# A change to a kernel

A Trainium2 kernel in raw Bass. Each change is traced through the code before it is run; then its result is given, and at the end why.

## The inputs

From the reference program:

~~~python
D_MODEL = 1024
BATCH = 1
SEQ = 512
DEPTH = 1
CHUNK = 64
Q_BLOCK = 128
NORM_EPS = 1e-6
MLA_HEADS = 8
MLA_Q_RANK = 384
MLA_KV_RANK = 256
MLA_NOPE = 64
MLA_ROPE = 32
MLA_QK_DIM = MLA_NOPE + MLA_ROPE
MLA_V = 64
ROPE_THETA = 10000.0
FOX_HEADS = 8
FOX_HEAD_DIM = 64
FOX_WIDTH = FOX_HEADS * FOX_HEAD_DIM
SSM_HEADS = 16
SSM_HEAD_DIM = 64
SSM_INNER = SSM_HEADS * SSM_HEAD_DIM
SSM_GROUPS = 2
SSM_STATE = 128
SSM_CONV = 4
SSM_XBC = SSM_INNER + 2 * SSM_GROUPS * SSM_STATE
D_FF = 2816
FFN_CONV = 3
N_BRANCH = 3
MLA_OUT = MLA_HEADS * MLA_V
MLA_IN = MLA_Q_RANK + MLA_KV_RANK + MLA_ROPE
FOX_IN = 3 * FOX_WIDTH + FOX_HEADS
SSM_IN = SSM_INNER + SSM_XBC + SSM_HEADS
GATE_IN = N_BRANCH * D_MODEL
D_IN = MLA_IN + FOX_IN + SSM_IN + GATE_IN
PLE_DIM = 256
BRANCH_WIDTH = D_MODEL // 2
N_BRANCH_2 = 4
SG_BLOCK = 128
SG_GROUPS = 4
SG_WIDTH = BRANCH_WIDTH
GLA_HEADS = 4
GLA_DK = 64
GLA_DV = BRANCH_WIDTH // GLA_HEADS
GLA_RANK = 16
GLA_TAU = 16.0
ATT_HEADS = 8
ATT_BAND = 9
def setup_inputs(seed=0):
    out = dict(first_inputs(seed))
    for name, value in second_inputs(seed + 1).items():
        if name != "x":
            out[name + "_2"] = value
    return out
def setup_inputs(seed=0):
    import zlib
    import numpy as np
    out = dict(_drawn_inputs(seed))
    spreads = {}
    factors = {'norm_mix_g': 3.041,
     'b_gate': 8.0,
     'mla_q_norm_g': 8.0,
     'mla_kv_norm_g': 8.0,
     'mla_q_gain': 8.0,
     'mla_k_gain': 8.0,
     'fox_q_gain': 8.0,
     'fox_k_gain': 8.0,
     'ssm_conv_b': 22.78,
     'ssm_D': 180.979,
     'ssm_norm_g': 20.242,
     'norm_ffn_g': 3.566,
     'ffn_conv_b': 7.219,
     'sg_ln_g_2': 42.073,
     'sg_ln_b_2': 172.765,
     'gla_b_a_2': 5.881,
     'gla_norm_g_2': 37.459,
     'conv_dw_b_2': 19.132,
     'conv_ln_g_2': 145.233,
     'conv_ln_b_2': 200.0,
     'b_gate_2': 29.6,
     'norm3_g_2': 200.0,
     'b_ple_gate_2': 200.0,
     'norm1_g_2': 2.783,
     'sg_b_2': 29.363,
     'gla_w_a2_2': 3.502,
     'att_rel_bias_2': 24.466,
     'norm2_g_2': 8.0,
     'p_2': 8.0,
     'w_ple_gate_2': 8.0,
     'w_ple_2': 8.0}
    for name, (base, spread) in spreads.items():
        noise = np.random.default_rng([zlib.crc32(name.encode()), seed]).standard_normal(out[name].shape)
        drawn = base * np.exp(spread * noise) if base else spread * noise
        out[name] = __import__('jax').numpy.asarray(drawn.astype(out[name].dtype))
    for name, factor in factors.items():
        out[name] = (out[name] * factor).astype(out[name].dtype)
    return out
~~~

## The kernel

This version passes the check below. Parts that the changes do not touch are left out, as marked.

~~~python
from contextlib import ExitStack
import numpy as np
import concourse.bass as bass
from concourse import mybir
F32 = mybir.dt.float32
F32R = mybir.dt.float32r
I32 = mybir.dt.int32
ALU = mybir.AluOpType
ACT = mybir.ActivationFunctionType
AX = mybir.AxisListType.X
P = 128
EPS = 1e-6
# ... lines 13 to 17 left out
def build(nc, A, out):
    S, DM = A["x"].shape[1:]
    NT = S // P
    KT = DM // P
    ROPE = 32
    NOPE = 64
    DQ = NOPE + ROPE
    HEADS = 8
    HD = 64
    SH = A["ssm_D"].shape[1]
    QR = A["mla_w_uq"].shape[1]
    KVR = A["mla_w_ukv"].shape[1]
    DFF = A["ffn_w_down"].shape[1]
    FT = DFF // P
    FA = FT // 2 + 1
    RING = 3
# ... lines 34 to 39 stand in the diff
            return ctx.enter_context(nc.sbuf_tensor(name, shape, dt))
# ... lines 41 to 46 stand in the diff
        with ExitStack() as again:
            WL = again.enter_context(nc.sbuf_tensor("WL", [P, RING, SLAB], F32R))
        W = sb("W", [P, RING, SLAB])
# ... lines 50 to 54 left out
        ident = sb("ident", [P, P])
        ones = sb("ones", [P, P])
        mask = sb("mask", [P, S])
        tri = sb("tri", [P, P])
        stat = sb("stat", [P, 64])
        stat2 = sb("stat2", [P, 64])
# ... lines 61 to 70 left out
        hb = sb("hb", [P, 8])
# ... lines 72 to 77 left out
        def at(off, *shape, area=None):
            n = int(np.prod(shape))
            v = (arena if area is None else area)[:, off:off + n]
            if len(shape) == 1:
                return v
            names = "abcd"[:len(shape)]
            return v.rearrange(f"p ({' '.join(names)}) -> p {' '.join(names)}",
                               **{c: s for c, s in zip(names, shape)})
        def bc(ap, shape):
            return ap.to_broadcast(shape)
        pe_done = sem("pe_done")
# ... lines 89 to 98 left out
        consts = sem("consts")
        rows_zero = sem("rows_zero")
        first_params_in = sem("first_params_in")
# ... lines 102 to 107 stand in the diff
        dve_chain = sem("dve_chain")
        pool_chain = sem("pool_chain")
        var_ready = sem("var_ready")
# ... lines 111 to 116 stand in the diff
        head_squares = sem("head_squares")
        dve_taps = sem("dve_taps")
        pool_taps = sem("pool_taps")
# ... lines 120 to 123 left out
        heads_ready = sem("heads_ready")
        probs_ready = sem("probs_ready")
        soft_ready = sem("soft_ready")
        f_ready = sem("f_ready")
# ... lines 128 to 213 left out
        GLU, CONV = 23040, 6144
        first_params = [p for p in place if p[1] < P]
        slab_of = {}
        def use(eng, name):
            eng.wait_ge(pe_done, R[name] + 1)
            return ps[R[name] % NB]
        def freed(ins, name):
            ins.then_inc(bank_free[R[name] % NB], 1)
        def taken(eng, name):
            eng.wait_ge(bank_free[R[name] % NB], R[name] // NB + 1)
# ... lines 224 to 228 left out
        def _(pe):
            parts = [0]
            def bank(name):
                r = len(R)
                R[name] = r
                slab_of[name] = len(slabs) - 1
                if r >= NB:
                    pe.wait_ge(bank_free[r % NB], r // NB)
                return ps[r % NB]
            def slab(kt, cols, *pieces):
                i = len(slabs)
                slabs.append((kt, cols, pieces))
                release.append(None)
                pe.wait_ge(slab_lo, i + 1)
                return [w[:, i % RING, 0:kt * cols].rearrange("p (k n) -> p k n", k=kt) for w in (WH, WL)]
            def slab_read():
                release[-1] = (pe_done, len(R))
# ... lines 246 to 252 left out
            def gemm_f(name, w, kt, c0, tiles, src, n0=0):
                for c in range(tiles):
                    b = bank((name, n0 + c))
                    for k in range(kt):
                        sl = slice(c0 + c * P, c0 + (c + 1) * P)
                        mm = product(b[:, :], [x[:, k, sl] for x in w], src(k), k == 0, k == kt - 1)
                    mm.then_inc(pe_done, 1)
            def gemm_t(name, w, kt, c0, n, src, half=0):
                for t in range(NT):
                    b = bank((name, t, half))
                    for k in range(kt):
                        mm = product(b[:, 0:n], src(k, t), [x[:, k, c0:c0 + n] for x in w], k == 0, k == kt - 1)
                    mm.then_inc(pe_done, 1)
            def gemm_t_long(name, full, c0, src, half=0, k0=0, kn=None):
                kn = KT if kn is None else kn
                banks = [bank((name, t, half)) for t in range(NT)]
                starts = list(range(kn % 4 - 4 if kn % 4 else 0, kn, 4))
                for ks in starts:
                    kt = ks + 4 - max(ks, 0)
                    ks = max(ks, 0)
                    w = slab(kt, 512, full[:, k0 + ks:k0 + ks + kt, c0:c0 + 512])
                    last_slab = ks + kt == kn
                    for t in range(NT):
                        for k in range(kt):
                            mm = product(banks[t][:, :], src(ks + k, t), [x[:, k, :] for x in w],
                                         ks + k == 0, last_slab and k == kt - 1)
                        if last_slab:
                            mm.then_inc(pe_done, 1)
                    if not last_slab:
                        mm.then_inc(slab_part, 1)
                        parts[0] += 1
                        release[-1] = (slab_part, parts[0])
                for t in range(NT):
                    slab_of[name, t, half] = len(slabs) - 1
                slab_read()
# ... lines 288 to 292 left out
            def hn(k):
                normed(k)
                return HH[:, k, :], HL[:, k, :]
            def hnt(k, t):
# ... lines 297 to 300 left out
            def win(c0, c1, name="w_in"):
                return A[name][0, :, c0:c1].rearrange("(k p) n -> p k n", p=P)
            def norm(tag, n):
                banks = [bank((tag, k)) for k in range(KT)]
                for t in range(NT):
                    pe.wait_ge(xn_ready, NT * n + t + 1)
                    for k in range(KT):
                        tr = pe.transpose(banks[k][:, t * P:(t + 1) * P],
                                          at(XN, NT, DM)[:, t, k * P:(k + 1) * P], ident[:, :])
# ... lines 310 to 316 stand in the diff
                    if s < N:
                        h, t = divmod(s, NT)
                        b = bank((tag, "S", s))
                        n = (t + 1) * P
                        if s == 0:
# ... lines 322 to 327 stand in the diff
                        b = bank((tag, "PT", i))
                        if i == 0:
                            keep_clock(b, KEEP["weights"])
                        pe.wait_ge(probs_ready, base + i + 1)
                        for kb in range(t + 1):
                            tr = pe.transpose(b[:, kb * P:(kb + 1) * P], p[:, i % 4, kb * P:(kb + 1) * P],
                                              ident[:, :])
                        tr.then_inc(pe_done, 1)
                    i = s - LAG_O
                    if 0 <= i < N:
# ... lines 338 to 340 left out
                        for kb in range(t + 1):
                            mm = pe.matmul(b[:, 0:HD], pts[:, i % 3, kb * P:(kb + 1) * P],
                                           v[:, kb, h * HD:(h + 1) * HD], start=(kb == 0), stop=(kb == t))
                        mm.then_inc(pe_done, 1)
                taken(pe, (tag, "O", N - 1))
                for k in range(4):
                    b = bank((tag, "OT", k))
                    for t in range(NT):
                        tr = pe.transpose(b[:, t * P:(t + 1) * P], o[:, t, k * P:(k + 1) * P], ident[:, :])
                    tr.then_inc(pe_done, 1)
            def turn_heads(tag, which, src, d):
                for h in range(HEADS):
                    b = bank((tag, which, h))
                    for t in range(NT):
                        tr = pe.transpose(b[0:d, t * P:(t + 1) * P], src[:, t, h, 0:d], ident[:, :])
                    tr.then_inc(pe_done, 1)
            def pe_init():
                pe.wait_ge(consts, 1)
                pe.wait_ge(first_params_in, 16 * len(first_params))
                pe.transpose(bank(("par", 0))[:, 0:P], rows[:, 0, :], ident[:, :]).then_inc(pe_done, 1)
            def pe_mla():
# ... lines 362 to 369 left out
                for i in range(1, NPAR):
                    b = bank(("par", i))
                    pe.transpose(b[:, 0:P], rows[:, i, :], ident[:, :]).then_inc(pe_done, 1)
                sq = at(15360, 5, S)
                cg = pair(2048, 5)
                taken(pe, ("c", 5))
                b = bank("kr")
                for t in range(NT):
                    tr = pe.transpose(b[:, t * ROPE:(t + 1) * ROPE], at(1024, S)[0:ROPE, t * P:(t + 1) * P],
                                      ident[0:ROPE, 0:ROPE])
# ... lines 380 to 390 stand in the diff
                    gemm_t("uq", w, 3, 0, 384, lambda k, t: [c[:, k, t * P:(t + 1) * P] for c in cg], half)
                    slab_read()
                w = slab(2, HEADS * P, A["mla_w_ukv"][0].rearrange("(k p) n -> p k n", p=P))
# ... lines 394 to 430 stand in the diff
                    w = slab(KT, 256, win(2216 + 256 * q, 2472 + 256 * q))
                    gemm_t("z", w, KT, 0, 256, hnt, q)
                    slab_read()
                def turn_conv(c):
# ... lines 435 to 437 left out
                    for t in range(NT):
                        tr = pe.transpose(b[:, t * P:(t + 1) * P], src[:, t * P:(t + 1) * P], ident[:, :])
                    tr.then_inc(pe_done, 1)
# ... lines 441 to 455 left out
                SS = at(19456, S)
                b = bank("ss")
                pe.wait_ge(ssm_rows, 3)
                for t in range(NT):
                    tr = pe.transpose(b[:, t * P:(t + 1) * P], SS[:, t * P:(t + 1) * P], ident[:, :])
                tr.then_inc(pe_done, 1)
                b = bank("cdec")
                EB = at(22536, NT, P)
                for t in range(NT):
                    mm = pe.matmul(b[:, t * SH:(t + 1) * SH], EB[0:SH, t, :], ident[0:SH, 0:SH],
                                   start=True, stop=True)
                mm.then_inc(pe_done, 1)
# ... lines 468 to 470 left out
                def yturn(t):
                    for half in range(2):
                        b = bank(("yT", t, half))
                        pe.wait_ge(yn_ready, t + 1)
                        for k in range(4):
                            tr = pe.transpose(b[:, k * P:(k + 1) * P],
                                              at(12288, NT, DM)[:, t, (4 * half + k) * P:(4 * half + k + 1) * P],
                                              ident[:, :])
                        tr.then_inc(pe_done, 1)
                for t in range(NT):
# ... lines 481 to 483 left out
                    for g in range(2):
                        mm = pe.matmul(b[:, g * P:(g + 1) * P], BC[:, g, tok], BC[:, 2 + g, tok],
                                       start=True, stop=True)
                    mm.then_inc(pe_done, 1)
                    def arow(q):
                        b = bank(("ai", t, q))
                        for j in range(4):
                            h = 4 * q + j
                            mm = pe.matmul(b[:, j * P:(j + 1) * P], bc(ident[0:SH, h:h + 1], [SH, P]),
                                           SS[0:SH, tok], start=True, stop=True)
                        mm.then_inc(pe_done, 1)
                    arow(0)
                    arow(1)
                    if t > 0:
                        taken(pe, ("up", t - 1, 1))
                        for g in range(2):
                            b = bank(("yo", t, g))
                            pe.matmul(b[:, :], BC[:, 2 + g, tok], St[:, g * 512:(g + 1) * 512],
                                      start=True, stop=True).then_inc(pe_done, 1)
                    if t < NT - 1:
                        for g in range(2):
# ... lines 505 to 508 left out
                            pe.matmul(b[:, :], Bt[:, t, g * P:(g + 1) * P], xw[:, g * 512:(g + 1) * 512],
                                      start=True, stop=True).then_inc(pe_done, 1)
                    pe.wait_ge(xdt_ready, t + 1)
                    for q in range(4):
# ... lines 513 to 520 left out
                        if q % 2 == 1:
                            mm.then_inc(pe_done, 1)
                        else:
                            mm.then_inc(yc_ready, 1)
# ... lines 525 to 779 left out
        def _(pool):
            chain = [0]
            def link(ins):
                chain[0] += 1
                ins.then_inc(pool_chain, 1)
                pool.wait_ge(pool_chain, chain[0])
# ... lines 786 to 792 left out
            def pool_init():
# ... lines 794 to 804 left out
                last.then_inc(consts, 1)
            def pool_ssm():
# ... lines 807 to 816 left out
                for t in range(NT):
# ... lines 818 to 826 left out
                    pool.tensor_tensor(hv(x), hv(x), bc(drow[:, :].unsqueeze(2), HQ), ALU.mult).then_inc(xd_ready, 1)
# ... lines 828 to 851 left out
            def pool_band():
# ... lines 853 to 855 left out
                pool.dma_start(rel_dram, bc(at(18752, 640)[0:HEADS, :].unsqueeze(1), [HEADS, P, 640])).then_inc(rel_out, 16)
# ... lines 857 to 874 left out
        def _(act):
            chain = [0]
            roots = [0]
            made = [0]
            def split(upto):
                while made[0] < min(upto + 1, len(slabs)):
                    j = made[0]
                    n = slabs[j][0] * slabs[j][1]
                    act.wait_ge(slab_in[j % RING], 16 * loaded(j))
                    act.activation(WH[:, j % RING, 0:n], W[:, j % RING, 0:n], ACT.Copy).then_inc(slab_hi, 1)
                    made[0] += 1
            def result(name):
                split(slab_of[name] + 1)
                return use(act, name)
            def link(ins):
                chain[0] += 1
                ins.then_inc(act_chain, 1)
                act.wait_ge(act_chain, chain[0])
            def root(view):
                roots[0] += 1
                act.wait_ge(var_ready, roots[0])
                act.activation(view, view, ACT.Sqrt).then_inc(root_ready, 1)
            def act_init():
                xr = A["x"][0].rearrange("(t p) d -> p t d", p=P)
                for t in range(NT):
                    act.dma_start(X[:, t, :], xr[:, t, :]).then_inc(x_in[t], 16)
                act.wait_ge(rows_zero, 1)
                for ap, start, n in first_params:
                    act.dma_start(rows[start % P:start % P + n, start // P, 0:ap.shape[1]], ap)\
                        .then_inc(first_params_in, 16)
            def square(t):
                act.activation(at(JUNK, NT, DM)[:, t, :], X[:, t, :], ACT.Square, accum_out=stat[:, t:t + 1])\
# ... lines 907 to 912 stand in the diff
                    if tag is None:
                        act.wait_ge(x_in[t], 16)
# ... lines 915 to 917 left out
                if n == 0:
                    split(1)
                    taken(act, ("par", 0))
# ... lines 921 to 927 stand in the diff
                    if s < N:
                        n = (s % NT + 1) * P
# ... lines 930 to 935 stand in the diff
                        b = use(act, (tag, "PT", i))
                        if i >= 3:
                            use(act, (tag, "O", i - 3))
                        freed(act.activation(pts[:, i % 3, 0:n], b[:, 0:n], ACT.Copy), (tag, "PT", i))
                for k in range(4):
                    b = use(act, (tag, "OT", k))
                    freed(act.activation(dst[:, k, :], b[:, :], ACT.Copy), (tag, "OT", k))
            def act_turn(tag, which, dst, d, gcol):
                for h in range(HEADS):
                    b = use(act, (tag, which, h))
                    freed(act.activation(dst[0:d, h, :], b[0:d, :], ACT.Copy, scale=gq[0:d, gcol:gcol + 1]), (tag, which, h))
            def act_mla():
# ... lines 948 to 954 stand in the diff
                freed(act.activation(at(1024, S)[0:ROPE, :], b[0:ROPE, :], ACT.Copy), ("c", 5))
                split(slab_of["kr"] + 2)
                root(stat[:, 0:8])
                act.wait_ge(cos_arg, 1)
# ... lines 959 to 965 stand in the diff
                    ins = act.activation(sq[:, t], Q[:, t], ACT.Square)
                ins.then_inc(head_squares, 1)
                root(stat2[:, 0:32])
                act.wait_ge(rst_ready, 1)
                for half in range(2):
                    for t in range(NT):
# ... lines 972 to 974 left out
                        act.activation(K[:, t, hs, 0:NOPE], bv[:, :, 0:NOPE], ACT.Copy, scale=stat[:, 4 + t:5 + t])
                        freed(act.activation(V[:, t, hs, :], bv[:, :, NOPE:P], ACT.Copy, scale=stat[:, 4 + t:5 + t]), ("ukv", t, half))
                taken(act, ("ukv", NT - 1, 1))
# ... lines 978 to 988 stand in the diff
                link(act.activation(a, v, ACT.Abs))
# ... lines 990 to 1016 stand in the diff
                    for t in range(NT):
                        b = result(("z", t, q))
# ... lines 1019 to 1021 left out
                def silu(c):
                    act.wait_ge(acc_ready, c + 1)
                    dst = acc[:, c % 2, :] if c < 8 else BC[:, c - 8, :]
                    act.activation(dst, acc[:, c % 2, :], ACT.Silu).then_inc(act_ready, 1)
# ... lines 1026 to 1038 left out
                SS = at(19456, S)
# ... lines 1040 to 1057 left out
                def scale(t):
                    act.wait_ge(ssm_rs, t + 1)
                    act.activation(xt[:, t, :], xt[:, t, :], ACT.Copy, scale=stat[:, t:t + 1]).then_inc(yn_ready, 1)
# ... lines 1061 to 1071 left out
            def act_gates(tag, kts, bname, sums):
# ... lines 1073 to 1075 left out
                for n, kt in enumerate(kts):
                    k0 = 4 * (n % 2) if kt == 4 else 0
                    before = n - 2 if kt == 4 else n - 1
                    if before >= 0:
                        result(((tag, "b", before, 1), 3))
                    for k in range(kt):
                        act.activation(ys[:, k0 + k, :], at(y0 + k * S, S), ACT.Copy).then_inc(hi_ready, 1)
                    y0 += kt * S
                    for cc in range(2):
# ... lines 1085 to 1092 left out
                        if n == len(kts) - 1:
                            for c in range(4):
# ... lines 1095 to 1097 left out
                                act.activation(mg[:, k, :], MG[:, k, :], ACT.Copy).then_inc(hi_ready, 1)
# ... lines 1099 to 1101 left out
            def act_ffn1(i0, i1):
# ... lines 1103 to 1108 left out
                def high(i):
                    act.wait_ge(prod_ready, i + 1)
                    act.activation(hh[:, i - i0, :], p[:, i % 2, :], ACT.Copy).then_inc(hi_ready, 1)
# ... lines 1112 to 1268 left out
        def _(dve):
# ... lines 1270 to 1273 left out
            def split(upto):
                while made[0] < min(upto + 1, len(slabs)):
                    j = made[0]
                    n = slabs[j][0] * slabs[j][1]
                    dve.wait_ge(slab_hi, j + 1)
                    dve.tensor_tensor(WL[:, j % RING, 0:n], W[:, j % RING, 0:n], plain(WH[:, j % RING, 0:n]),
                                      ALU.subtract).then_inc(slab_lo, 1)
                    made[0] += 1
            def result(name):
                split(slab_of[name] + 1)
                return use(dve, name)
            def copied(name):
                split(slab_of[name] + 1)
                taken(dve, name)
# ... lines 1288 to 1295 left out
            def link(ins):
                chain[0] += 1
                ins.then_inc(dve_chain, 1)
                dve.wait_ge(dve_chain, chain[0])
            def rstd(view, n):
                roots[0] += 1
                dve.tensor_scalar(view, view, 1.0 / n, EPS, ALU.mult, ALU.add).then_inc(var_ready, 1)
                dve.wait_ge(root_ready, roots[0])
                link(dve.reciprocal(view, view))
# ... lines 1305 to 1308 left out
            def dve_tables():
# ... lines 1310 to 1345 left out
                dve.tensor_scalar(hb[0:SH, 4:5], hb[0:SH, 5:6], -1.0, None, ALU.mult).then_inc(par_ready, 1)
                dve.wait_ge(par_ready, 1)
            def scaled(t, nth, dst):
                dve.wait_ge(ssq_ready, SSQ[nth] + t + 1)
# ... lines 1350 to 1355 stand in the diff
                        if half == 1:
                            scaled(t, n, at(XN, NT, DM)[:, t, :]).then_inc(xn_ready, 1)
                if tag is None:
                    taken(dve, ("par", 0))
                    for t in range(NT):
                        scaled(t, n, at(XN, NT, DM)[:, t, :]).then_inc(xn_ready, 1)
# ... lines 1362 to 1368 stand in the diff
                    if s < N:
                        t = s % NT
                        n = (t + 1) * P
                        b = use(dve, (tag, "S", s))
                        if s >= 4:
                            use(dve, (tag, "PT", s - 4))
# ... lines 1375 to 1380 stand in the diff
                        b = use(dve, (tag, "O", i))
                        dve.wait_ge(probs_ready, base + i + 1)
                        link(dve.reciprocal(rowinv[:, i:i + 1], rowsum[:, i:i + 1]))
                        freed(dve.tensor_scalar(o[:, t, h * HD:(h + 1) * HD], b[:, 0:HD], rowinv[:, i:i + 1],
                                               None, ALU.mult), (tag, "O", i))
            def head_norm(T, sq, d, col0, nth):
                Tv = T.rearrange("p t h d -> p (t h) d")[:, :, 0:d]
                sv = sq.rearrange("p (a d) -> p a d", d=d)
                st = stat2[:, col0:col0 + 32]
                dve.wait_ge(head_squares, nth)
                link(dve.tensor_reduce(st, sv, AX, ALU.add))
                rstd(st, d)
                link(dve.tensor_tensor(Tv, Tv, bc(st.unsqueeze(2), [P, 32, d]), ALU.mult))
            def rope(T, gain, tmp):
                H2 = ROPE // 2
                Tv = T.rearrange("p t h d -> p (t h) d")
# ... lines 1397 to 1408 left out
            def dve_mla():
                Q, K = at(7168, NT, HEADS, DQ), at(10240, NT, HEADS, DQ)
                ch, cl = split_at(2048, 5, S), split_at(2048 + 5 * S, 5, S)
                for i in range(5):
# ... lines 1413 to 1418 stand in the diff
                                        [P, NT, HEADS, ROPE])), "kr")
                split(slab_of["kr"] + 2)
                b = use(dve, "cstat")
# ... lines 1422 to 1425 left out
                dve.nop().then_inc(rst_ready, 1)
                dve_tables()
                Qf = at(7168, NT, HEADS * DQ)
                for half in range(2):
                    for t in range(NT):
                        b = result(("uq", t, half))
# ... lines 1432 to 1473 stand in the diff
                def take(c):
                    b = use(dve, ("xtok", c))
                    src = b[:, :].rearrange("p (t f) -> p t f", t=NT)
                    dst = xt[:, :, c * P:(c + 1) * P] if c < 8 else Bt[:, :, (c - 8) * P:(c - 7) * P]
# ... lines 1478 to 1494 left out
                SS = at(19456, S)
                v, a = at(23552, S)[0:SH, :], at(24064, S)[0:SH, :]
                w = at(24576, S)[0:SH, :]
                EB = at(22536, NT, P)
                split(slab_of["z", 0, 2])
                dve.wait_ge(soft_ready, 2)
# ... lines 1501 to 1515 left out
                last = dve.tensor_copy(EB[0:SH, :, :],
                                       bc(SS[96:96 + SH, :].rearrange("p (t l) -> p t l", t=NT)[:, :, P - 1:P],
                                          [SH, NT, P]))
                last.then_inc(ssm_rows, 1)
# ... lines 1520 to 1536 left out
                def variance(t):
# ... lines 1538 to 1540 left out
                    dve.tensor_scalar(v, v, 1.0 / DM, EPS, ALU.mult, ALU.add).then_inc(var_ready, 1)
                def reciprocal(t):
                    dve.wait_ge(root_ready, roots[0])
                    dve.reciprocal(stat[:, t:t + 1], stat[:, t:t + 1]).then_inc(ssm_rs, 1)
# ... lines 1545 to 1551 left out
                for t in range(NT):
# ... lines 1553 to 1570 left out
                    def mix(q):
# ... lines 1572 to 1574 left out
                        if q >= 2:
                            dve.wait_ge(yc_ready, 2 * t + 1) if q == 2 else use(dve, ("yd", t, 0))
# ... lines 1577 to 1920 left out
    shape = inputs["x"].shape
# ... lines 1922 to 1925 left out
~~~

## The check

Each version is built for the chip and then run in the instruction-level simulator with its race detector on. The run must end, and the outputs must be finite and agree with the reference within bounds. A version can fail by a data race, a semaphore race, a deadlock, NaN or inf, wrong values, a read of memory that it has not written, or a refusal by the build. The simulator fills memory that was never written with NaN and refuses most reads of bytes that still belong to an earlier tile. The race detector takes semaphore waits and drains, with what follows from them, as order. Queue order serves between TensorE's matmuls and transposes, except in the row-tile case below; on another engine it does not order a compute instruction's write after an earlier compute instruction's read, whatever the distance. It also counts as data races, when nothing orders them, two engines on one PSUM bank and 32-partition quadrant, reads included; two matmuls from different row tiles of one tiling mode into one bank and quadrant; and two Pool instructions in which different Q7 cores both read or both write the same 16 partitions, the cores being counted from each operand's start partition. A wait on an engine's compute instruction covers its earlier compute instructions. Most reads of SBUF or PSUM bytes last written under another tensor's name are refused, padding included.

## Change 1, to the kernel above

~~~diff
--- before.py
+++ after.py
@@ -34,6 +34,8 @@
     SLAB = 256 * KT
     NB = 8
     LAG_T, LAG_O = 3, 5
+    FK_AT, FT_AT, FV_AT = 4, 10, 18
+    FQ_NORM, FK_NORM = 7, 13
     stages = STAGES if STOP is None else STAGES[:STAGES.index(STOP) + 1]
     with ExitStack() as ctx:
         def sb(name, shape, dt=F32):
@@ -41,6 +43,15 @@
         def sem(name):
             return ctx.enter_context(nc.semaphore(name))
         X = sb("X", [P, NT, DM])
+        spare = X[:, :, :].rearrange("p t d -> p (t d)")
+        def beside(off, *shape):
+            n = int(np.prod(shape))
+            v = spare[:, off:off + n]
+            if len(shape) == 1:
+                return v
+            names = "abcd"[:len(shape)]
+            return v.rearrange(f"p ({' '.join(names)}) -> p {' '.join(names)}",
+                               **{c: s for c, s in zip(names, shape)})
         HH, HL = sb("HH", [P, KT, S], F32R), sb("HL", [P, KT, S], F32R)
         AREA = 25600
         WH = sb("WH", [P, RING, SLAB], F32R)
@@ -102,6 +113,7 @@
         params_in = sem("params_in")
         small_in = sem("small_in")
         x_in = [sem(f"x_in{t}") for t in range(NT)]
+        x_again = sem("x_again")
         ple_added = sem("ple_added")
         out_done = sem("out_done")
         act_chain = sem("act_chain")
@@ -111,6 +123,9 @@
         root_ready = sem("root_ready")
         par_ready = sem("par_ready")
         ssq_ready = sem("ssq_ready")
+        square_sums = sem("square_sums")
+        head_sums = sem("head_sums")
+        squares_in = sem("squares_in")
         xn_ready = sem("xn_ready")
         mask_ready = sem("mask_ready")
         glu_ready = sem("glu_ready")
@@ -310,7 +325,7 @@
                         if t == NT - 1:
                             tr.then_inc(pe_done, 1)
                 waited[:] = [tag, 0]
-            def attention(tag, nth, before, lhs, rhs, v, p, pts, o):
+            def attention(tag, nth, before, lhs, rhs, v, p, pts, o, beside_scores=None):
                 N = HEADS * NT
                 base = N * nth
                 for s in range(N + LAG_O):
@@ -322,6 +337,8 @@
                             keep_clock(b, KEEP["scores"])
                             taken(pe, before)
                         pe.matmul(b[:, 0:n], lhs(h, t), rhs(h, n), start=True, stop=True).then_inc(pe_done, 1)
+                        if beside_scores is not None:
+                            beside_scores(s)
                     i = s - LAG_T
                     if 0 <= i < N:
                         t = i % NT
@@ -380,11 +397,11 @@
                 tr.then_inc(pe_done, 1)
                 b = bank("cstat")
                 taken(pe, ("c", 4))
-                for j, (k0, kn) in enumerate(((0, 3), (3, 2))):
+                pe.wait_ge(square_sums, 2)
+                for j, k in enumerate((0, 3)):
                     for t in range(NT):
-                        for k in range(kn):
-                            mm = pe.matmul(b[:, 4 * j + t:4 * j + t + 1], sq[:, k0 + k, t * P:(t + 1) * P],
-                                           ones[:, 0:1], start=(k == 0), stop=(k == kn - 1))
+                        mm = pe.matmul(b[:, 4 * j + t:4 * j + t + 1], sq[:, k, t * P:(t + 1) * P],
+                                       ones[:, 0:1], start=True, stop=True)
                 mm.then_inc(pe_done, 1)
                 for half in range(2):
                     w = slab(3, 384, A["mla_w_uq"][0].rearrange("(k p) n -> p k n", p=P)[:, :, half * 384:half * 384 + 384])
@@ -394,37 +411,41 @@
                 for half in range(2):
                     gemm_t("ukv", w, 2, half * 512, 512, lambda k, t: [c[:, 3 + k, t * P:(t + 1) * P] for c in cg], half)
                 slab_read()
+                full = A["w_in"][0].rearrange("(k p) n -> p k n", p=P)
+                gemm_t_long("fq", full, 672, hnt)
+                w = slab(KT, P, win(2208, 2208 + P))
+                gemm_f("fsm", w, KT, 0, 1, hn)
+                slab_read()
                 pe.wait_ge(heads_ready, 1)
                 turn_heads("mla", "QT", at(7168, NT, HEADS, DQ), DQ)
                 pe.wait_ge(heads_ready, 2)
                 turn_heads("mla", "KT", at(10240, NT, HEADS, DQ), DQ)
                 QT, KT_ = at(15360, HEADS, S), at(19456, HEADS, S)
+                def beside_scores(s):
+                    if s == FK_AT:
+                        gemm_t_long("fk", full, 1184, hnt)
+                    elif s == FT_AT:
+                        pe.wait_ge(f_ready, 1)
+                        b = bank("FT")
+                        Fc = at(6144, S)
+                        for t in range(NT):
+                            tr = pe.transpose(b[:, t * HEADS:(t + 1) * HEADS], Fc[0:HEADS, t * P:(t + 1) * P],
+                                              ident[0:HEADS, 0:HEADS])
+                        tr.then_inc(pe_done, 1)
+                    elif s == FV_AT:
+                        gemm_t_long("fv", full, 1696, hnt)
                 attention("mla", 0, ("mla", "KT", HEADS - 1), lambda h, t: QT[0:DQ, h, t * P:(t + 1) * P],
                           lambda h, n: KT_[0:DQ, h, 0:n],
-                          at(13312, NT, 512), at(2048, 4, S), at(4096, 3, S), at(23552, NT, 512))
+                          at(13312, NT, 512), at(2048, 4, S), at(4096, 3, S), at(23552, NT, 512), beside_scores)
             def pe_fox():
-                full = A["w_in"][0].rearrange("(k p) n -> p k n", p=P)
-                gemm_t_long("fq", full, 672, hnt)
-                gemm_t_long("fk", full, 1184, hnt)
-                w = slab(KT, P, win(2208, 2208 + P))
-                gemm_f("fsm", w, KT, 0, 1, hn)
-                slab_read()
-                gemm_t_long("fv", full, 1696, hnt)
-                pe.wait_ge(f_ready, 1)
-                b = bank("FT")
-                Fc = at(24704, S)
-                for t in range(NT):
-                    tr = pe.transpose(b[:, t * HEADS:(t + 1) * HEADS], Fc[0:HEADS, t * P:(t + 1) * P],
-                                      ident[0:HEADS, 0:HEADS])
-                tr.then_inc(pe_done, 1)
                 pe.wait_ge(heads_ready, 3)
-                turn_heads("fox", "QT", at(4096, NT, HEADS, 66), 66)
+                turn_heads("fox", "QT", beside(0, NT, HEADS, 66), 66)
                 pe.wait_ge(heads_ready, 4)
-                turn_heads("fox", "KT", at(6208, NT, HEADS, 66), 66)
-                QT, KT_ = at(10368, HEADS, S), at(14464, HEADS, S)
+                turn_heads("fox", "KT", at(7168, NT, HEADS, 66), 66)
+                QT, KT_ = at(15360, HEADS, S), at(19456, HEADS, S)
                 attention("fox", 1, ("fox", "KT", HEADS - 1), lambda h, t: QT[0:66, h, t * P:(t + 1) * P],
                           lambda h, n: KT_[0:66, h, 0:n],
-                          at(8320, NT, 512), at(20608, 4, S), at(22656, 3, S), at(18560, NT, 512))
+                          at(9280, NT, 512), at(4096, 4, S), at(11328, 3, S), at(23552, NT, 512))
             def pe_ssm():
                 acc = at(21512, 2, S)
                 def z(q):
@@ -907,6 +928,9 @@
                     .then_inc(ssq_ready, 1)
                 root(stat[:, t:t + 1])
             def act_norm(n, gain, tag=None):
+                if n == 1:
+                    xr = A["x"][0].rearrange("(t p) d -> p t d", p=P)
+                    act.dma_start(X[:, :, :], xr).then_inc(x_again, 16)
                 if tag is not None:
                     act_only_splits(tag)
                 for t in range(NT):
@@ -921,7 +945,7 @@
                 for k in range(KT):
                     b = use(act, (f"n{n + 1}", k))
                     act.activation(HH[:, k, :], b[:, :], ACT.Copy, scale=pcol(gain, k)).then_inc(hi_ready, 1)
-            def attention(tag, nth, p, pts, dst):
+            def attention(tag, nth, p, pts, dst, beside_scores=None):
                 N = HEADS * NT
                 base = N * nth
                 for s in range(N + LAG_T):
@@ -930,6 +954,8 @@
                         taken(act, (tag, "S", s))
                         act.activation(p[:, s % 4, 0:n], p[:, s % 4, 0:n], ACT.Exp, bias=rowneg[:, s:s + 1],
                                        scale=-1.0, accum_out=rowsum[:, s:s + 1]).then_inc(probs_ready, 1)
+                        if beside_scores is not None:
+                            beside_scores(s)
                     i = s - LAG_T
                     if 0 <= i < N:
                         n = (i % NT + 1) * P
@@ -948,7 +974,7 @@
                 cg, sq = split_at(2048, 5, S), at(15360, 5, S)
                 for i in range(5):
                     b = result(("c", i))
-                    act.activation(sq[:, i, :], b[:, :], ACT.Square)
+                    act.activation(sq[:, i, :], b[:, :], ACT.Square).then_inc(squares_in, 1)
                     act.activation(cg[:, i, :], b[:, :], ACT.Copy,
                                    scale=pcol("q_g", i) if i < 3 else pcol("kv_g", i - 3)).then_inc(hi_ready, 1)
                 b = result(("c", 5))
@@ -959,7 +985,7 @@
                 act.activation(hb[0:SH, 5:6], hb[0:SH, 2:3], ACT.Exp)
                 act.activation(cosin[:, :, :, :], cosin[:, :, :, :], ACT.Sin).then_inc(cos_done, 1)
                 Q, K, V = at(7168, NT, HEADS, DQ), at(10240, NT, HEADS, DQ), at(13312, NT, HEADS, HD)
-                split(slab_of["ukv", 0, 0])
+                split(slab_of["ukv", 0, 0] + 1)
                 sq = at(15360, 3072).rearrange("p (t h d) -> p t h d", t=NT, h=HEADS)
                 for t in range(NT):
                     taken(act, ("uq", t, 1))
@@ -978,11 +1004,46 @@
                 taken(act, "kr")
                 act.activation(at(19456, 3072).rearrange("p (a d) -> p a d", d=DQ),
                                K.rearrange("p t h d -> p (t h) d"), ACT.Square).then_inc(head_squares, 1)
+                split(slab_of["fsm", 0])
                 root(stat2[:, 32:64])
+                Qa, Ka, V2 = beside(0, NT, HEADS, 66), at(7168, NT, HEADS, 66), at(9280, NT, 512)
+                for t in range(NT):
+                    b = result(("fq", t, 0))
+                    freed(act.activation(Qa[:, t, :, 0:HD], b[:, :].rearrange("p (h d) -> p h d", h=HEADS), ACT.Copy), ("fq", t, 0))
                 act.wait_ge(par_ready, 1)
+                b = result(("fsm", 0))
+                v, a = at(5632, S)[0:HEADS, :], at(6144, S)[0:HEADS, :]
+                softplus(v, a, b[0:HEADS, :], hb[0:HEADS, 3:4], -1.0, ("fsm", 0))
+                split(slab_of["fk", 0, 0])
                 act_turn("mla", "QT", at(15360, HEADS, S), DQ, 0)
                 act_turn("mla", "KT", at(19456, HEADS, S), DQ, 1)
-                attention("mla", 0, at(2048, 4, S), at(4096, 3, S), at(0, 4, S))
+                def fox_squares(T):
+                    act.activation(beside(2112, 3 * HEADS, HD), T.rearrange("p t h d -> p (t h) d")[:, 0:3 * HEADS, 0:HD], ACT.Square)
+                    act.activation(at(6656, HEADS, HD), T.rearrange("p t h d -> p (t h) d")[:, 3 * HEADS:, 0:HD], ACT.Square)\
+                        .then_inc(head_squares, 1)
+                def beside_scores(s):
+                    if s == FK_AT:
+                        split(slab_of["fk", 0, 0])
+                        for t in range(NT):
+                            b = result(("fk", t, 0))
+                            freed(act.activation(Ka[:, t, :, 0:HD], b[:, :].rearrange("p (h d) -> p h d", h=HEADS), ACT.Copy), ("fk", t, 0))
+                    elif s == FQ_NORM:
+                        taken(act, ("fq", NT - 1, 0))
+                        fox_squares(Qa)
+                    elif s == FQ_NORM + 3:
+                        root(stat2[:, 0:32])
+                    elif s == FK_NORM:
+                        taken(act, ("fk", NT - 1, 0))
+                        act.wait_ge(head_sums, 2)
+                        fox_squares(Ka)
+                    elif s == FK_NORM + 4:
+                        root(stat2[:, 32:64])
+                    elif s == FV_AT:
+                        split(slab_of["fv", 0, 0])
+                        for t in range(NT):
+                            b = result(("fv", t, 0))
+                            freed(act.activation(V2[:, t, :], b[:, :], ACT.Copy), ("fv", t, 0))
+                attention("mla", 0, at(2048, 4, S), at(4096, 3, S), at(0, 4, S), beside_scores)
             def softplus(v, a, ps_in, bias, scale, name):
                 freed(act.activation(v, ps_in, ACT.Identity, bias=bias, scale=scale), name)
                 taken(act, name)
@@ -990,27 +1051,9 @@
                 link(act.activation(a, a, ACT.Exp, scale=-1.0))
                 act.activation(a, a, ACT.Ln, bias=1.0).then_inc(soft_ready, 1)
             def act_fox():
-                Ka, V = at(6208, NT, HEADS, 66), at(8320, NT, 512)
-                for t in range(NT):
-                    b = result(("fk", t, 0))
-                    freed(act.activation(Ka[:, t, :, 0:HD], b[:, :].rearrange("p (h d) -> p h d", h=HEADS), ACT.Copy), ("fk", t, 0))
-                Qa = at(4096, NT, HEADS, 66)
-                for T, off, last in ((Qa, 10368, "fq"), (Ka, 14464, "fk")):
-                    taken(act, (last, NT - 1, 0))
-                    act.activation(at(off, 2048).rearrange("p (a d) -> p a d", d=HD),
-                                   T.rearrange("p t h d -> p (t h) d")[:, :, 0:HD], ACT.Square)\
-                        .then_inc(head_squares, 1)
-                b = result(("fsm", 0))
-                v, a = at(23168, S)[0:HEADS, :], at(23680, S)[0:HEADS, :]
-                softplus(v, a, b[0:HEADS, :], hb[0:HEADS, 3:4], -1.0, ("fsm", 0))
-                for t in range(NT):
-                    b = result(("fv", t, 0))
-                    freed(act.activation(V[:, t, :], b[:, :], ACT.Copy), ("fv", t, 0))
-                root(stat2[:, 0:32])
-                root(stat2[:, 32:64])
-                act_turn("fox", "QT", at(10368, HEADS, S), 66, 2)
-                act_turn("fox", "KT", at(14464, HEADS, S), 66, 3)
-                attention("fox", 1, at(20608, 4, S), at(22656, 3, S), at(2048, 4, S))
+                act_turn("fox", "QT", at(15360, HEADS, S), 66, 2)
+                act_turn("fox", "KT", at(19456, HEADS, S), 66, 3)
+                attention("fox", 1, at(4096, 4, S), at(11328, 3, S), at(2048, 4, S))
             def act_ssm():
                 SZ = at(8192, NT, DM)
                 def z(q):
@@ -1350,6 +1393,8 @@
                 rstd(stat[:, t:t + 1], DM)
                 return dve.tensor_scalar(dst, X[:, t, :], stat[:, t:t + 1], None, ALU.mult)
             def dve_norm(n, gain, tag=None):
+                if n == 1:
+                    dve.wait_ge(x_again, 16)
                 for half in range(2 if tag is not None else 0):
                     for t in range(NT):
                         add(tag, t, half)
@@ -1362,7 +1407,7 @@
                     split(1)
                 for k in range(KT):
                     low_of_product(HL[:, k, :], (f"n{n + 1}", k), pcol(gain, k), HH[:, k, :])
-            def attention(tag, nth, p, mask, o):
+            def attention(tag, nth, p, mask, o, beside_scores=None):
                 N = HEADS * NT
                 base = N * nth
                 for s in range(N + LAG_O + 1):
@@ -1375,6 +1420,8 @@
                         freed(dve.tensor_tensor_reduce(out=p[:, s % 4, 0:n], in0=b[:, 0:n], in1=mask(s // NT)[:, S - n:S],
                                                  scale=1.0, scalar=3.0e38, op0=ALU.add, op1=ALU.min,
                                                  accum_out=rowneg[:, s:s + 1]), (tag, "S", s))
+                        if beside_scores is not None:
+                            beside_scores(s)
                     i = s - LAG_O - 1
                     if 0 <= i < N:
                         h, t = divmod(i, NT)
@@ -1413,6 +1460,12 @@
                     low_of_product(cl[:, i, :], ("c", i), pcol("q_g", i) if i < 3 else pcol("kv_g", i - 3),
                                    ch[:, i, :])
                 split(slab_of["kr"] + 1)
+                sq = at(15360, 5, S)
+                dve.wait_ge(squares_in, 3)
+                link(dve.tensor_tensor(sq[:, 0, :], sq[:, 0, :], sq[:, 1, :], ALU.add))
+                dve.tensor_tensor(sq[:, 0, :], sq[:, 0, :], sq[:, 2, :], ALU.add).then_inc(square_sums, 1)
+                dve.wait_ge(squares_in, 5)
+                dve.tensor_tensor(sq[:, 3, :], sq[:, 3, :], sq[:, 4, :], ALU.add).then_inc(square_sums, 1)
                 b = use(dve, "kr")
                 freed(dve.tensor_copy(K[:, :, :, NOPE:DQ],
                                      bc(b[:, 0:NT * ROPE].rearrange("p (t d) -> p t d", t=NT).unsqueeze(2),
@@ -1432,42 +1485,64 @@
                         freed(dve.tensor_scalar(Qf[:, t, half * 384:half * 384 + 384], b[:, 0:384],
                                                 stat[:, t:t + 1], None, ALU.mult), ("uq", t, half))
                 taken(dve, ("uq", NT - 1, 1))
+                split(slab_of["ukv", 0, 0] + 1)
                 head_norm(Q, at(15360, 3072), DQ, 0, 1)
+                copied(("ukv", NT - 1, 1))
+                split(slab_of["fq", 0, 0])
                 rope(Q, qgr, at(15360, 2048))
                 dve.nop().then_inc(heads_ready, 1)
-                copied(("ukv", NT - 1, 1))
                 taken(dve, "kr")
+                split(slab_of["fsm", 0])
                 head_norm(K, at(19456, 3072), DQ, 32, 2)
                 rope(K, kgr, at(19456, 2048))
                 dve.nop().then_inc(heads_ready, 1)
+                split(slab_of["fk", 0, 0])
+                Qa, Ka = beside(0, NT, HEADS, 66), at(7168, NT, HEADS, 66)
+                def beside_scores(s):
+                    if s == 2:
+                        dve.wait_ge(soft_ready, 1)
+                        v, a = at(5632, S)[0:HEADS, :], at(6144, S)[0:HEADS, :]
+                        link(dve.scalar_tensor_tensor(v, v, 0.0, a, ALU.max, ALU.add))
+                        dve.tensor_tensor_scan(a, bc(ones[0:HEADS, 0:1], [HEADS, S]), v, 0.0, ALU.mult, ALU.subtract)\
+                            .then_inc(f_ready, 1)
+                    elif s == FK_AT:
+                        split(slab_of["fk", 0, 0] + 1)
+                    elif s == FT_AT:
+                        b = use(dve, "FT")
+                        f = b[:, 0:NT * HEADS].rearrange("p (t h) -> p t h", t=NT)
+                        dve.tensor_copy(Qa[:, :, :, HD], f)
+                        freed(dve.tensor_scalar(Ka[:, :, :, HD + 1], f, -1.0, None, ALU.mult), "FT")
+                        dve.memset(Qa[:, :, :, HD + 1], 1.0)
+                        dve.memset(Ka[:, :, :, HD], 1.0)
+                    elif s == FQ_NORM + 1:
+                        fox_sums(0, 3)
+                    elif s == FQ_NORM + 5:
+                        fox_scale(Qa, 0)
+                    elif s == FK_NORM + 1:
+                        fox_sums(32, 4)
+                    elif s == FK_NORM + 6:
+                        fox_scale(Ka, 32)
+                    elif s == FV_AT:
+                        split(slab_of["fv", 0, 0] + 1)
                 dve.wait_ge(mask_ready, 1)
-                attention("mla", 0, at(2048, 4, S), lambda h: mask, at(23552, NT, 512))
+                attention("mla", 0, at(2048, 4, S), lambda h: mask, at(23552, NT, 512), beside_scores)
+            def fox_sums(col0, nth):
+                st = stat2[:, col0:col0 + 32]
+                dve.wait_ge(head_squares, nth)
+                dve.tensor_reduce(st[:, 0:3 * HEADS], beside(2112, 3 * HEADS, HD), AX, ALU.add).then_inc(head_sums, 1)
+                dve.tensor_reduce(st[:, 3 * HEADS:], at(6656, HEADS, HD), AX, ALU.add).then_inc(head_sums, 1)
+                dve.wait_ge(head_sums, 2 * (nth - 2))
+                roots[0] += 1
+                dve.tensor_scalar(st, st, 1.0 / HD, EPS, ALU.mult, ALU.add).then_inc(var_ready, 1)
+            def fox_scale(T, col0):
+                Tv = T.rearrange("p t h d -> p (t h) d")[:, :, 0:HD]
+                st = stat2[:, col0:col0 + 32]
+                dve.wait_ge(root_ready, roots[0])
+                link(dve.reciprocal(st, st))
+                dve.tensor_tensor(Tv, Tv, bc(st.unsqueeze(2), [P, 32, HD]), ALU.mult).then_inc(heads_ready, 1)
             def dve_fox():
-                Qa, Ka = at(4096, NT, HEADS, 66), at(6208, NT, HEADS, 66)
-                for t in range(NT):
-                    b = result(("fq", t, 0))
-                    freed(dve.tensor_copy(Qa[:, t, :, 0:HD], b[:, :].rearrange("p (h d) -> p h d", h=HEADS)), ("fq", t, 0))
-                split(slab_of["fv", NT - 1, 0] + 1)
-                dve.wait_ge(soft_ready, 1)
-                v, a, sp, Fc = (at(23168 + 512 * i, S)[0:HEADS, :] for i in range(4))
-                link(dve.scalar_tensor_tensor(sp, v, 0.0, a, ALU.max, ALU.add))
-                dve.tensor_tensor_scan(Fc, bc(ones[0:HEADS, 0:1], [HEADS, S]), sp, 0.0, ALU.mult, ALU.subtract)\
-                    .then_inc(f_ready, 1)
-                b = use(dve, "FT")
-                f = b[:, 0:NT * HEADS].rearrange("p (t h) -> p t h", t=NT)
-                dve.tensor_copy(Qa[:, :, :, HD], f)
-                freed(dve.tensor_scalar(Ka[:, :, :, HD + 1], f, -1.0, None, ALU.mult), "FT")
-                link(dve.memset(Qa[:, :, :, HD + 1], 1.0))
-                taken(dve, "FT")
-                taken(dve, ("fq", NT - 1, 0))
-                head_norm(Qa, at(10368, 2048), HD, 0, 3)
-                dve.nop().then_inc(heads_ready, 1)
-                link(dve.memset(Ka[:, :, :, HD], 1.0))
-                taken(dve, ("fk", NT - 1, 0))
-                head_norm(Ka, at(14464, 2048), HD, 32, 4)
-                dve.nop().then_inc(heads_ready, 1)
                 dve.wait_ge(mask_ready, 2)
-                attention("fox", 1, at(20608, 4, S), lambda h: mask, at(18560, NT, 512))
+                attention("fox", 1, at(4096, 4, S), lambda h: mask, at(23552, NT, 512))
             def dve_ssm():
                 raw, acc = at(20480, 2, 516), at(21512, 2, S)
                 xt, Bt = at(12288, NT, DM), at(18432, NT, 256)
~~~

### Trace

1. Diff, in order.
- Constants `FK_AT..FK_NORM`. `spare`/`beside` view X as 4096 floats per partition.
- New semaphores: `x_again`, `square_sums`, `head_sums`, `squares_in`.
- PE `attention` gains a hook after each S matmul.
- `cstat` becomes one matmul per column over pre-summed squares.
- fq and fsm move ahead of the mla head turns; fk, FT and fv move into mla attention.
- fox buffers: Qa in X at 0; Ka 7168; V2 9280; p 4096; pts 11328; QT 15360; KT 19456; o 23552.
- DVE: waits for `x_again`; sums squares; softplus tail, FT, sums and scale go in the hook.

2. Is cstat still summed correctly? ACT increments `squares_in` per square. DVE waits 3, adds sq[1] into sq[0] with `link`, then adds sq[2] (`square_sums` 1). It waits 5, then adds sq[4] into sq[3] (`square_sums` 2). PE waits 2 and reads k = 0 and 3 into columns 0-3 and 4-7. Each column is a lone start/stop matmul, so clearing the bank's bits loses no partial sum. The later ACT overwrite of 15360 follows `taken(("uq", t, 1))`, hence PE's cstat and DVE's adds.

3. Slabs before attention. Let ukv be slab u: uq u-2 and u-1, fq u+1 and u+2, fsm u+3, fk u+4 and u+5, fv u+6 and u+7. With RING 3, slab j reuses the place of j-3.
- ACT `split(slab_of["ukv", 0, 0] + 1)` makes u+1, needing PE past u-2. That gemm needs stat roots, already served, and DVE's `split(slab_of["kr"] + 2)` = u-1. DVE makes u in `result(("uq", t, 1))`.
- DVE splits u+1 before `head_norm(Q...)`; ACT has already made its high part.
- DVE `split(slab_of["fq", 0, 0])` = u+2 waits for ACT's `split(slab_of["fsm", 0])`. That follows the ukv copies and K squares, which do not need DVE past Q's root, already sent.
- DVE then makes u+3 and runs K's norm. ACT's `root(stat2[:, 32:64])` stands after its split, so there is no cycle.
- DVE follows with u+5 after the ropes.

4. Banks before attention: fsm takes the bank of ukv half 1 t 0, QT3 that of fq 0, QT7 that of fsm. ACT frees ukv, then fq, then fsm, before `act_turn`. PE can always proceed.

5. Does fk inside attention deadlock? Relative to S0 = 0: S1 1, S2 2, S3 3, PT0 4, S4 5, fk 6-9, PT1 10, S5 11, PT2 12, O0 13, S6 14. fk2 and fk3 need S0 and S1 freed by DVE. S6 needs fk0, freed by ACT in its s = 4 hook, before ACT's PT1 copy. DVE's `split(slab_of["fk", 0, 0] + 1)` = u+6 needs ACT's `result(("fk", 0, 0))`, which splits before it waits on PE. u+6 needs fsm done, and it is.

6. Is fv, at s = 18, tighter? Before fv0, backwards: S18, O12, PT14, S17, O11, PT13, S16, O10. fv0 needs O10 (DVE s = 16), fv1 S16, fv2 PT13 (ACT s = 16), fv3 O11 (DVE s = 17). All precede the s = 18 hooks. O12, freed only after DVE's hook, is not needed by fv. DVE's u+7 and u+8 come from ACT's split and `result` at s = 18, after exp 18, which needs only S18. u+8 needs fk done.

7. Hook waits in order. `soft_ready` at DVE s = 2 precedes attention on ACT. PE's `f_ready` at s = 10 is met by DVE s = 2; DVE uses FT at s = 10. ACT squares Qa at 7; DVE sums at 8; ACT roots at 10; DVE scales at 12. Ka: 13, 14, 17, 19. `roots[0]` rises at 8 and 14, with the scales at 12 and 19, so each wait names its own root. `pe_done` stays in bank order because each inserted group ends before PT is allocated.

8. Are the squares' buffers ordered? First user: `beside(2112, 24, 64)` ends at 3648 of 4096; `at(6656, 8, 64)` ends at 7168, where Ka starts. The Ka squares overwrite both, after `act.wait_ge(head_sums, 2)`, both reduces. DVE's scalar step waits 2, then 4, so the reduces have landed. `fox_scale` writes Qa after `head_squares` 3, so ACT's reads are over.

9. Arena overlaps. v 5632-6144 and a 6144-6656 cover the low halves of cg, last read by PE's ukv, which precedes fsm. mla pts end at 5632. Ka 7168-9280 and V2 9280-11328 cover mla Q and K; PE's turns precede fk and fv. Fox p 4096-6144 covers mla pts and v; DVE's wait on O31 and the FT wait come first. Fox pts 11328-12864 cover old K only. o ends at 25600, AREA's end.
The scan writes `a` from v; the preceding read of a is linked. `f_ready` then goes to PE, whose FT completion returns to DVE.

10. FT columns: DVE writes columns 64 and 65 of Qa and Ka, ACT and the scale columns 0-63, so they are disjoint. The memsets have no increment, but `heads_ready` 3 comes from a later DVE instruction and so covers them before PE's fox turns.

11. X as scratch: does anyone still need the old data? Norm 0's ACT squares reach DVE by `ssq_ready`, DVE's reads reach PE by `xn_ready`, and PE's results reach ACT before Qa's first copy. At norm 1 the DMA follows ACT's waits on fox QT and OT (PE's reads of Qa) and on the fourth `var_ready` (DVE's reduces of 2112). ACT's own square writes are covered by `head_squares` to DVE to that root. Its input is the original x, and DVE's `wait_ge(x_again, 16)` precedes every `add`. The full 16 means the data has landed, as the Trainium skill's DMA page, "DMA: Bandwidth & Descriptors", states. ACT's wait for the added X, lines 913-917, is partly left out.

12. Would SSM collide with the new fox places? DVE has passed O31, thus all S, PT and O reads. Only o at 23552 is still read by OT after that. DVE's writes there in dve_ssm stand behind `soft_ready` 2, which ACT reaches after its OT copies. Pool's tables and the mask's second writing are left out, so nothing is read into them.

13. Operands: matmul inputs from X are F32 in SBUF like the arena's; ACT and DVE touch PSUM, DMA only SBUF. The removed fox waits (`taken(FT)`, `taken(fq)`) have their replacements in `heads_ready` and the ACT hook.

14. Weighing: no cycle, unordered pair or stale read appears in the printed lines. The riskiest new access is the X scratch with its reload, closed by ACT's `use` of the fox turns and `dve.wait_ge(x_again, 16)`. The left-out Pool lines are the residue of doubt. The forecast is a pass.

Verdict before the run: it passes the check (chance of passing: 82 in 100).

### Result

The version passed the check. It also gave the right result on a Trainium2 chip.

## Why change 1 passed

A near version deadlocked:

~~~text
DeadlockException: Deadlock detected!
simulate(): machine quiescent with 9 timeline(s) still parked — deadlock:
  Core 0: ACT waits for DVE, DVE waits for ACT.
  Core 0: ACT is stuck at I-11971 (Activation, kernel.py:955): bank_free6 (Sem107) is 9 and must be >= 10. DVE I-17666 (ISA, kernel.py:1420) would add 1, but comes 7 instructions after I-14236, where DVE is stuck; 93 more instructions would add to it.
  Core 0: DVE is stuck at I-14236 (Reciprocal, kernel.py:1347): root_ready (Sem136) is 7 and must be >= 8. ACT I-11978 (Activation, kernel.py:917) would add 1, but comes 5 instructions after I-11971, where ACT is stuck; 30 more instructions would add to it.
[cut]
~~~

From that version to this one:

~~~diff
--- before.py
+++ after.py
@@ -1031,5 +1031,5 @@
                         taken(act, ("fq", NT - 1, 0))
                         fox_squares(Qa)
-                    elif s == FQ_NORM + 2:
+                    elif s == FQ_NORM + 3:
                         root(stat2[:, 0:32])
                     elif s == FK_NORM:
@@ -1037,5 +1037,5 @@
                         act.wait_ge(head_sums, 2)
                         fox_squares(Ka)
-                    elif s == FK_NORM + 2:
+                    elif s == FK_NORM + 4:
                         root(stat2[:, 32:64])
                     elif s == FV_AT:
@@ -1515,14 +1515,17 @@
                         dve.memset(Qa[:, :, :, HD + 1], 1.0)
                         dve.memset(Ka[:, :, :, HD], 1.0)
-                    elif s == FQ_NORM:
-                        fox_norm(Qa, 0, 3)
-                    elif s == FK_NORM:
-                        fox_norm(Ka, 32, 4)
+                    elif s == FQ_NORM + 1:
+                        fox_sums(0, 3)
+                    elif s == FQ_NORM + 5:
+                        fox_scale(Qa, 0)
+                    elif s == FK_NORM + 1:
+                        fox_sums(32, 4)
+                    elif s == FK_NORM + 6:
+                        fox_scale(Ka, 32)
                     elif s == FV_AT:
                         split(slab_of["fv", 0, 0] + 1)
                 dve.wait_ge(mask_ready, 1)
                 attention("mla", 0, at(2048, 4, S), lambda h: mask, at(23552, NT, 512), beside_scores)
-            def fox_norm(T, col0, nth):
-                Tv = T.rearrange("p t h d -> p (t h) d")[:, :, 0:HD]
+            def fox_sums(col0, nth):
                 st = stat2[:, col0:col0 + 32]
                 dve.wait_ge(head_squares, nth)
@@ -1530,5 +1533,11 @@
                 dve.tensor_reduce(st[:, 3 * HEADS:], at(6656, HEADS, HD), AX, ALU.add).then_inc(head_sums, 1)
                 dve.wait_ge(head_sums, 2 * (nth - 2))
-                rstd(st, HD)
+                roots[0] += 1
+                dve.tensor_scalar(st, st, 1.0 / HD, EPS, ALU.mult, ALU.add).then_inc(var_ready, 1)
+            def fox_scale(T, col0):
+                Tv = T.rearrange("p t h d -> p (t h) d")[:, :, 0:HD]
+                st = stat2[:, col0:col0 + 32]
+                dve.wait_ge(root_ready, roots[0])
+                link(dve.reciprocal(st, st))
                 dve.tensor_tensor(Tv, Tv, bc(st.unsqueeze(2), [P, 32, HD]), ALU.mult).then_inc(heads_ready, 1)
             def dve_fox():
~~~

The easiest place to break is the root exchange inside mla attention. ACT cannot leave score step s until `taken(act, (tag, "S", s))`, and only DVE frees that bank. A DVE hook that waits for a root placed at a later ACT step therefore stops both engines.

The near version did this. At `s == FQ_NORM` (7) DVE ran `fox_norm`, whose `rstd` waits for `root_ready`. ACT's `root(stat2[:, 0:32])` stood at step 9. The message has DVE at a Reciprocal with `root_ready` 7, needing 8, and ACT at an Activation whose missing `bank_free6` increment is DVE's score reduce 7 instructions past its stop. That is S8, since DVE stopped in its step 7 hook, after it had freed S7. The seven served roots are four for X, one for cstat and one each for mla Q and K.

The passing version splits the norm. `fox_sums(0, 3)` at DVE step 8 waits for ACT's squares of step 7 and increments `var_ready`, but does not wait for the root. DVE goes on to free S9 and S10, ACT roots at 10, and `fox_scale(Qa, 0)` waits at 12. For Ka the steps are 14, 17 and 19, so S17 is free before DVE waits. The rule comes from the code and the message: each wait must follow every score that the awaited root needs.

The trace in hindsight. The forecast was right. Step 7 decided it: it lists 7, 8, 10, 12 and 13, 14, 17, 19 with the right roots. It did not spell out that DVE frees S9 and S10 between sums and scale, which is what removes the cycle.

Step 11 is false in "the fourth `var_ready`": the root after the Ka reduce is the ninth, since the message has seven before fox Q's eighth.

Steps 11 and 12 rested partly on left-out lines (the wait for the added X, Pool's tables). The simulator run settles them for the checker, and the separate chip run gave the right result.

To carry over. When a norm is moved into hooks of a loop shared by two engines, check that the engine waiting for the root has already freed every score bank that the other engine must pass before it issues that root.
